# A change to a kernel

A Trainium2 kernel in Tile for eight cores. Each change is traced through the code before it is run; then its result is given, and at the end why.

## The inputs

From the reference program:

~~~python
D_MODEL = 1024
BATCH = 1
SEQ = 512
DEPTH = 2
GRID_W = 64
CTX_LEN = 256
CONV_WIDTH = 512
CONV_TAPS = 3
HG_WIDTH = 512
HG_HEADS = 4
HG_HEAD_DIM = HG_WIDTH // HG_HEADS
MIX_WIDTH = CONV_WIDTH + HG_WIDTH
PROJ_WIDTH = 3 * CONV_WIDTH + 5 * HG_WIDTH
PROJ_SPLITS = (CONV_WIDTH, 2 * CONV_WIDTH, 3 * CONV_WIDTH, 3 * CONV_WIDTH + HG_WIDTH, 3 * CONV_WIDTH + 2 * HG_WIDTH, 3 * CONV_WIDTH + 3 * HG_WIDTH, 3 * CONV_WIDTH + 4 * HG_WIDTH)
CTX_STATE_LO = 3 * CONV_WIDTH + HG_WIDTH
CTX_STATE_HI = 3 * CONV_WIDTH + 4 * HG_WIDTH
CHUNK = 16
N_GROUPS = 4
EXPERTS_PER_GROUP = 8
N_EXPERTS = N_GROUPS * EXPERTS_PER_GROUP
TOP_K = 2
D_EXPERT = 512
ROUTE_BLOCK = 128
N_MOD = 6
NORM_EPS = 1e-6
kernel_name = 'hybrid_conv_hgrn2_hmoe_dit'
_first_inputs = setup_float32
_narrow_inputs = setup_float32
~~~

The reference program's inputs, by name, type and shape, before any split over the cores:

~~~text
x: bfloat16 [1, 512, 1024]
c: bfloat16 [1, 1024]
ctx: bfloat16 [1, 256, 1024]
c_ctx: bfloat16 [1024]
norm_w: bfloat16 [2, 2, 1024]
w_ada: bfloat16 [2, 1024, 6144]
b_ada: bfloat16 [2, 6144]
w_in: bfloat16 [2, 1024, 4096]
conv_w: bfloat16 [2, 3, 512]
conv_norm_w: bfloat16 [2, 512]
hg_lb: bfloat16 [2, 2, 512]
hg_norm_w: bfloat16 [2, 128]
w_out: bfloat16 [2, 1024, 1024]
w_rg: bfloat16 [2, 1024, 4]
b_rg: bfloat16 [2, 4]
w_re: bfloat16 [2, 1024, 32]
b_re: bfloat16 [2, 32]
w_e_gu: bfloat16 [2, 32, 1024, 1024]
w_e_down: bfloat16 [2, 32, 512, 1024]
final_norm_w: bfloat16 [1024]
~~~

## The kernel

This version passes the check below. Parts that the changes do not touch are left out, as marked.

~~~python
import numpy as np
import ml_dtypes
import concourse.bass as bass
from concourse import mybir
F32 = mybir.dt.float32
BF = mybir.dt.bfloat16
U32 = mybir.dt.uint32
I32 = mybir.dt.int32
ACT = mybir.ActivationFunctionType
ALU = mybir.AluOpType
AX = mybir.AxisListType
DBG = None
NC = 8
GROUP = [list(range(NC))]
EPS = 1e-6
LOG_FLOOR = 2e-9
LEVELS = (64, 32, 16, 8)
NSET = 6
def input_shard_spec():
    A = ("core_a", "core_b", "hbm")
    return {
        "x": (None, A, None),
        "ctx": (None, A, None),
        "w_ada": (None, None, A),
        "b_ada": (None, A),
        "conv_w": (None, None, A),
        "hg_lb": (None, None, A),
        "w_e_gu": (None, A, None, None),
        "w_e_down": (None, A, None, None),
    }
def _const_tables():
# ... lines 32 to 34 left out
    W = np.zeros((n, 2, NSET, n), np.float32)
# ... lines 36 to 46 left out
    wo = np.zeros((n, 2, n), np.float32)
    wo[:, 0] = tau > t
    wo[:, 1] = tau < t
    ident = np.eye(n, dtype=np.float32)
# ... lines 51 to 65 left out
C_W = 0
C_WO = C_W + 2 * NSET * 128
C_SU = C_WO + 256
C_IOTA = C_SU + 128
C_MASK = C_IOTA + 128
C_ONES = C_MASK + 96
C_M128 = C_ONES + 128
C_CM = C_M128 + 128
C_END = C_CM + 128
R_FN = 0
R_HG = 8
R_CN = 10
R_LB = 18
R_CV = 20
R_C, R_CC, R_BA, R_NW = 0, 8, 16, 28
def kernel(tc, ins, outs):
    nc = tc.nc
    pid = nc.partition_id()
    out = outs[0]
    V, S, G, T = nc.vector, nc.scalar, nc.gpsimd, nc.tensor
    def dbg(name, ap):
        if DBG is None:
            return
        sh = list(ap.shape)
        d = nc.dram_tensor("dbg_" + name, sh, ap.dtype)
        DBG.append("dbg_" + name)
        nc.sync.dma_start(out=d.ap() if hasattr(d, "ap") and callable(getattr(d, "ap")) else d[tuple(slice(None) for _ in sh)], in_=ap)
    from contextlib import ExitStack
    with ExitStack() as es:
        ET = mybir.EngineType
# ... lines 96 to 100 left out
        class _Cur:
            def tile(self, *a, **k):
                return self.cur.tile(*a, **k)
# ... lines 104 to 108 left out
        def ps(shape, dt=F32, name="ps"):
            return pp.tile(shape, dt, name=name, tag="ps")
        vca = ipool.tile([60, 128], BF, name="vca")
        vec = cpool.tile([32, 128], BF, name="vec")
        ca = cpool.tile([128, 256], BF, name="ca")
        cb = cpool.tile([128, C_END], BF, name="cb")
        xin = ipool.tile([96, 1024], BF, name="xin")
        ta, tb = _const_tables()
        cadram = nc.inline_tensor(ta, name="catab")
        cdram = nc.inline_tensor(tb, name="ctab")
        wada0 = ipool.tile([128, 8, 768], BF, name="wada0")
# ... lines 120 to 130 left out
        hdram = nc.inline_tensor(np.array([[1.0, 0.0]] * 4 + [[0.0, 1.0]] * 4, np.float32), name="hvtab")
        hv01 = cpool.tile([64, 2], F32, name="hv01")
        ident = ca[:, 0:128]
        ones = cb[:, C_ONES:C_ONES + 128]
        def load_win(l, gate=None):
            w = wpool.tile([128, 8, 640], BF, name="win", tag="win")
            if gate is not None:
                gate(w[:, 0, 128:129])
            src = ins["w_in"][l].rearrange("(kt p) c -> p kt c", p=128)
            for dst, sec in ((128, 4), (192, 5), (0, 3), (64, 3), (384, 0), (448, 7), (512, 1), (576, 2)):
                nc.sync.dma_start(out=w[:, :, dst:dst + 64], in_=src[:, :, bass.ds(pid * 64 + sec * 512, 64)])
            nc.sync.dma_start(out=w[:, :, 256:384], in_=src[:, :, bass.ds((pid // 2) * 128 + 6 * 512, 128)])
            return w
        def load_wout(l, gate=None):
            wr = wpool.tile([128, 4, 1024], BF, name="wor", tag="wor")
            wc = wpool.tile([128, 4, 1024], BF, name="woc", tag="woc")
            if gate is not None:
                gate(wc[:, 0, 0:1])
            nc.sync.dma_start(out=wc[:], in_=ins["w_out"][l, 0:512, :].rearrange("(r p) d -> p r d", p=128))
            nc.sync.dma_start(out=wr[:], in_=ins["w_out"][l, 512:1024, :].rearrange("(h p) d -> p h d", p=128))
            wr36 = wpool.tile([128, 8, 36], BF, name="wr36", tag="wr36")
            nc.sync.dma_start(out=wr36[:, :, 0:4], in_=ins["w_rg"][l].rearrange("(kt p) c -> p kt c", p=128))
            nc.sync.dma_start(out=wr36[:, :, 4:36], in_=ins["w_re"][l].rearrange("(kt p) c -> p kt c", p=128))
            wrf = wpool.tile([128, 8, 36], F32, name="wrf", tag="wrf")
            brf = wpool.tile([128, 36], BF, name="brf", tag="brf")
            nc.sync.dma_start(out=brf[:, 0:4], in_=ins["b_rg"][l:l + 1, :].broadcast_to([128, 4]))
            nc.sync.dma_start(out=brf[:, 4:36], in_=ins["b_re"][l:l + 1, :].broadcast_to([128, 32]))
            return wr, wc, wrf, brf, wr36
        def load_expert(l, e, p, gate=None):
            gu = p.tile([128, 8, 1024], BF, name="gu", tag="gu", bufs=3 if p is epool else 1)
            dn = p.tile([128, 4, 1024], BF, name="dn", tag="dn", bufs=3 if p is epool else 1)
            if gate is not None:
                gate(gu[:, 0, 0:1])
            for h in range(2):
                nc.sync.dma_start(out=gu[:, 4 * h:4 * h + 4, :], in_=ins["w_e_gu"][l, e, 512 * h:512 * h + 512].rearrange("(kt p) c -> p kt c", p=128))
            nc.sync.dma_start(out=dn[:], in_=ins["w_e_down"][l, e].rearrange("(kt p) c -> p kt c", p=128))
            return gu, dn
        win = [load_win(0), None]
        nc.sync.dma_start(out=cb[:], in_=cdram[:, :])
        nc.sync.dma_start(out=hv01[:], in_=hdram[bass.ds(pid, 1), :].broadcast_to([64, 2]))
        nc.sync.dma_start(out=vec[R_FN:R_FN + 8, :], in_=ins["final_norm_w"].rearrange("(a p) -> a p", p=128))
        nc.sync.dma_start(out=vec[R_HG:R_HG + 2, :], in_=ins["hg_norm_w"][:, :])
        nc.sync.dma_start(out=vec[R_CN:R_CN + 8, :], in_=ins["conv_norm_w"].rearrange("l (r p) -> (l r) p", p=128))
        nc.sync.dma_start(out=vec[R_LB:R_LB + 2, :].rearrange("l (d c) -> l d c", d=2), in_=ins["hg_lb"].rearrange("d l c -> l d c"))
        nc.sync.dma_start(out=vec[R_CV:R_CV + 6, 0:64], in_=ins["conv_w"].rearrange("l t c -> (l t) c"))
        vap = ps([128, 60], BF)
        T.transpose(vap[:], vca[:], ca[0:60, 0:60])
        vat = cpool.tile([128, 60], F32, name="vat")
        V.tensor_copy(vat[:], vap[:])
        sc = cpool.tile([128, 8, 2], BF, name="sc")
        S.activation(sc[:], vat[:, R_C:R_C + 16].rearrange("p (v k) -> p k v", v=2), ACT.Silu)
        def ada(l, w):
            mine = cpool.tile([128, 12], F32, name="mine", tag="mine", bufs=2)
            p_ = ps([128, 6, 2])
            for j in range(6):
                for kt in range(8):
                    T.matmul(p_[:, j, :], lhsT=w[:, kt, j * 128:j * 128 + 128], rhs=sc[:, kt, :], start=(kt == 0), stop=(kt == 7))
            V.tensor_tensor(mine[:].rearrange("p (j v) -> p j v", v=2), p_[:], vat[:, R_BA + 6 * l:R_BA + 6 * l + 6].unsqueeze(2).broadcast_to([128, 6, 2]), op=ALU.add)
            return mine
        allm = [cpool.tile([128, 8, 12], F32, name="allm", tag="allm%d" % l) for l in range(2)]
        xT = cpool.tile([128, 8, 96], F32, name="xT")
# ... lines 192 to 195 left out
        epst = cpool.tile([128, 1], F32, name="epst")
        V.memset(epst[:], EPS)
        mine0 = ada(0, wada0)
        with tc.collective(replica_groups=GROUP, shared_outs=[allm[0][:]], sems=1) as cc:
            (recv,) = cc.sems
            inc = cc.remote_dma_broadcast_einops(allm[0][:], mine0[:], remote_sem=recv, repeat="R p f -> S p R f")
            cc.wait_inc(recv, inc, acquire=[allm[0][:]])
        init_es.close()
        def expand(l):
            al = allm[l][:].rearrange("p r (j v) -> p (r j) v", v=2)
            mods = {m: al[:, 8 * m:8 * m + 8, :] for m in (2, 5)}
            for i, (ms, mc) in enumerate(((0, 1), (3, 4))):
                a1 = cpool.tile([128, 8, 2], F32, name="a1", tag="a1_%d" % i, bufs=2)
                nw = vat[:, R_NW + 16 * l + 8 * i:R_NW + 16 * l + 8 * i + 8].unsqueeze(2).broadcast_to([128, 8, 2])
                V.scalar_tensor_tensor(a1[:], al[:, 8 * mc:8 * mc + 8, :], 1.0, nw, op0=ALU.add, op1=ALU.mult)
                mods["A%d" % i] = a1[:]
                mods["B%d" % i] = al[:, 8 * ms:8 * ms + 8, :]
            return mods
        def halves(nt):
            return [(0, 0, 64)] + ([(1, 64, 96)] if nt == 96 else [])
        def mtt(dst, src, mod, nt, op, k0=0, k1=8):
            for v, c0, c1 in halves(nt):
                V.tensor_tensor(dst[:, :, c0:c1], src[:, :, c0:c1], mod[:, k0:k1, v:v + 1].broadcast_to([128, k1 - k0, c1 - c0]), op=op)
        def rstd_of(ssps, dst):
            lnv = pool.tile(list(dst.shape), F32, name="lnv", tag="lnv%d" % dst.shape[-1])
            S.activation(lnv[:], ssps, ACT.Ln, bias=epst[0:dst.shape[0], :])
            S.activation(dst, lnv[:], ACT.Exp, scale=-0.5)
        def norm_stats(nt):
            S.preload_act_table_set("natural_log_exp_and_others")
            sq = pool.tile([128, 8, nt], BF, name="sq", tag="sq")
            S.activation(sq[:], xT[:, :, 0:nt], ACT.Square)
            p_ = ps([128, nt])
            for dt in range(8):
                T.matmul(p_[:], lhsT=ca[:, 128:256], rhs=sq[:, dt, :], start=(dt == 0), stop=(dt == 7))
            r = pool.tile([128, nt], F32, name="rstd", tag="rstd%d" % nt)
            rstd_of(p_[:], r[:])
            return r
        def normmod(mods, i, nt, dst, dstb):
            xn = pool.tile([128, 8, nt], F32, name="xn", tag="xn")
            r = norm_stats(nt)
            mtt(xn[:], xT[:, :, 0:nt], mods["A%d" % i], nt, ALU.mult)
            if i == 0:
                S.preload_act_table_set("silu_and_others")
            V.tensor_tensor(xn[:], xn[:], r[:].unsqueeze(1).broadcast_to([128, 8, nt]), op=ALU.mult)
            if dst is not None:
                mtt(dst, xn[:], mods["B%d" % i], nt, ALU.add)
                S.copy(dstb, dst)
            else:
                mtt(dstb, xn[:], mods["B%d" % i], nt, ALU.add)
        def mixer(l, every, mid):
            last = l == 1
            w = win[l]
            ntk = 64 if last else 96
            groups = ("lat",) if last else ("lat", "ctx")
            send = pool.tile([128, 8, 2, ntk], BF, name="send", tag="send")
            def tok_rhs(g, kt):
                return every[0][:, kt] if g == "lat" else every[1][:, kt]
            def tile_lhs(ti, kt):
                if ti < 4:
                    return every[0][:, kt, 2 * ti:2 * ti + 2, :]
                return every[1][:, kt, 4 * (ti - 4):4 * (ti - 4) + 4, :]
            lgf = pool.tile([128, 6, 128], BF, name="lgf", tag="lgf")
            kt_ = pool.tile([128, 6, 128], BF, name="ktok", tag="ktok")
            vt_ = pool.tile([128, 6, 128], BF, name="vtok", tag="vtok")
            th = pool.tile([128, 6, 128], F32, name="th", tag="th")
# ... lines 261 to 278 left out
            qc = pool.tile([128, 768], BF, name="qc", tag="qc")
            kc = pool.tile([128, 768], BF, name="kc", tag="kc")
            gpos = {"lat": (0, 512), "ctx": (512, 256)}
            for g in groups:
                o, n = gpos[g]
                p_ = ps([128, n])
                for kt in range(8):
                    T.matmul(p_[:], lhsT=w[:, kt, 128:256], rhs=tok_rhs(g, kt), start=(kt == 0), stop=(kt == 7))
                S.activation(kc[:, o:o + n], p_[:], ACT.Tanh, scale=0.5)
                if last:
                    V.tensor_scalar(kc[:, o:o + n], kc[:, o:o + n], lbv[:, 1:2], lbv[:, 2:3], op0=ALU.mult, op1=ALU.add)
                else:
                    V.tensor_scalar(kc[:, o:o + n], kc[:, o:o + n], -0.5, 0.5, op0=ALU.mult, op1=ALU.add)
# ... lines 292 to 294 left out
                sq = pool.tile([128, n], F32, name="sigq", tag="sigq")
                S.activation(sq[:], p_[:], ACT.Tanh, scale=0.5)
                V.scalar_tensor_tensor(qc[:, o:o + n], sq[:], 1.0, p_[:], op0=ALU.add, op1=ALU.mult)
            for g in groups:
                o, n = gpos[g]
                p1 = ps([128, n])
                for kt in range(8):
                    T.matmul(p1[:], lhsT=w[:, kt, 384:512], rhs=tok_rhs(g, kt), start=(kt == 0), stop=(kt == 7))
                p2 = ps([128, n])
                for kt in range(8):
                    T.matmul(p2[:], lhsT=w[:, kt, 512:640], rhs=tok_rhs(g, kt), start=(kt == 0), stop=(kt == 7))
                c0, c1 = (0, 64) if g == "lat" else (64, 96)
                sg = pool.tile([128, n], F32, name="sigg", tag="sigq")
                S.activation(sg[64:128, :], p1[64:128, :], ACT.Tanh, scale=0.5)
                V.scalar_tensor_tensor(send[64:128, :, 0, c0:c1], sg[64:128, :].rearrange("p (r t) -> p r t", r=8), 1.0, p1[64:128, :].rearrange("p (r t) -> p r t", r=8), op0=ALU.add, op1=ALU.mult)
                bgs = pool.tile([64, n], BF, name="bgs", tag="bgs")
                S.activation(bgs[:], p1[0:64, :], ACT.Copy)
                hvs = pool.tile([64, n], F32, name="hvs", tag="hvs")
                S.activation(hvs[:], p2[64:128, :], ACT.Copy)
                pc = ps([64, n])
                if g == "lat":
                    V.tensor_tensor(upl[:, 1:9, 1:65], p2[0:64, :].rearrange("p (r t) -> p r t", r=8), hvs[:].rearrange("p (r t) -> p r t", r=8), op=ALU.mult)
# ... lines 317 to 320 left out
                for i, (ap, di) in enumerate(taps):
                    T.matmul(pc[:], lhsT=dgs[l][:, di, :], rhs=ap, start=(i == 0), stop=(i == len(taps) - 1))
                V.tensor_tensor(send[0:64, :, 0, c0:c1], pc[:].rearrange("p (r t) -> p r t", r=8), bgs[:].rearrange("p (r t) -> p r t", r=8), op=ALU.mult)
            mid()
            big = pool.tile([128, 6144], BF, name="big", tag="big")
            S.preload_act_table_set("natural_log_exp_and_others")
            S.activation(lgf[:], th[:], ACT.Ln, scale=1.0 if last else 0.5)
            E = big[:, 0:3072].rearrange("p (s t c) -> p s t c", t=6, s=4)
            ED = big[:, 3072:4608].rearrange("p (a t c) -> p a t c", a=2, t=6)
            EI = big[:, 4608:5376].rearrange("p (t c) -> p t c", t=6)
            KO = big[:, 5376:6144].rearrange("p (t c) -> p t c", t=6)
            tiles = (0, 1, 2, 3) if last else (0, 1, 2, 3, 4, 5)
            for ti in tiles:
                pl = ps([128, 512])
                pd = ps([128, 256])
# ... lines 336 to 350 left out
            dch = pool.tile([128, 6], F32, name="dch", tag="dch")
            S.activation(dch[:], pt[:], ACT.Exp)
            eo = pool.tile([128, 6, 128], BF, name="eo", tag="eo")
            for d in range(2):
                p_ = ps([128, 6, 64])
                T.matmul(p_[:], lhsT=cb[:, C_WO + d * 128:C_WO + d * 128 + 128], rhs=lgf[:, :, d * 64:d * 64 + 64], start=True, stop=True)
                S.activation(eo[:, :, d * 64:d * 64 + 64], p_[:], ACT.Exp)
            V.tensor_tensor(KO, eo[:], kt_[:], op=ALU.mult)
            Sb = pool.tile([128, 6, 128], BF, name="Sb", tag="Sb")
            if not last:
                G.memset(Sb[0:64, 4, :], 0.0)
                G.memset(Sb[64:128, 5, :], 0.0)
            stp = None
            for i in range(5):
# ... lines 365 to 367 left out
                st = pool.tile([128, 128], F32, name="st", tag="st", bufs=3)
# ... lines 369 to 377 left out
            QD = pool.tile([128, 768], BF, name="QD", tag="QD")
            KD = pool.tile([128, 768], BF, name="KD", tag="KD")
            QI = pool.tile([128, 768], BF, name="QI", tag="QI")
            for g in groups:
# ... lines 382 to 386 left out
                    def half(ap, par):
                        return ap.rearrange("p t (b two h) -> p (t b) two h", two=2, h=H)[:, :, par, :]
# ... lines 389 to 412 left out
                c3 = pool.tile([128, 3, nt, 32], F32, name="c3", tag="c3")
                c1 = pool.tile([128, nt, 32], F32, name="c1", tag="c1")
# ... lines 415 to 419 left out
                P = pool.tile([128, nt, 128], BF, name="P", tag="P")
# ... lines 421 to 433 left out
        def combine(l, rx, wo, mods, nt):
            wr, wc, wrf, brf, wr36 = wo
            V.tensor_copy(wrf[:], wr36[:])
            o = pool.tile([128, 4, nt], F32, name="osum", tag="osum")
            rv = rx[:].rearrange("p (h two) a t -> p h two a t", two=2)
            V.tensor_tensor(o[:], rv[:, :, 0, 1, 0:nt], rv[:, :, 1, 1, 0:nt], op=ALU.add)
            sqo = pool.tile([128, 4, nt], BF, name="sqo", tag="sqo")
            S.activation(sqo[:], o[:], ACT.Square)
            sqc = pool.tile([128, 8, nt], BF, name="sqc", tag="sqc")
            S.activation(sqc[0:64], rx[0:64, :, 0, 0:nt], ACT.Square)
            p_ = ps([128, 4, nt])
            T.matmul(p_[:], lhsT=cb[:, C_M128:C_M128 + 128], rhs=sqo[:], start=True, stop=True)
            p2 = ps([64, nt])
            for r in range(8):
                T.matmul(p2[:], lhsT=cb[0:64, C_CM:C_CM + 64], rhs=sqc[0:64, r, :], start=(r == 0), stop=(r == 7))
            rso = pool.tile([128, 4, nt], F32, name="rso", tag="rso")
            rsc = pool.tile([64, nt], F32, name="rsc", tag="rsc")
            rstd_of(p_[:], rso[:])
            rstd_of(p2[:], rsc[:])
            yr = pool.tile([128, 4, nt], BF, name="yr", tag="yr")
            yc = pool.tile([128, 4, nt], BF, name="yc", tag="yc")
            V.tensor_tensor(o[:], o[:], rso[:], op=ALU.mult)
            V.scalar_tensor_tensor(yr[0:64], o[0:64], vt[0:64, R_HG + l:R_HG + l + 1], rv[64:128, :, 0, 0, 0:nt], op0=ALU.mult, op1=ALU.mult)
            V.scalar_tensor_tensor(yr[64:128], o[64:128], vt[64:128, R_HG + l:R_HG + l + 1], rv[64:128, :, 1, 0, 0:nt], op0=ALU.mult, op1=ALU.mult)
            for b in range(2):
                V.tensor_tensor(yc[64 * b:64 * b + 64], rv[0:64, :, b, 0, 0:nt], rsc[:].unsqueeze(1).broadcast_to([64, 4, nt]), op=ALU.mult)
            for hf in range(2):
                p_ = ps([128, 4, 128])
                for j in range(4):
                    dt = hf * 4 + j
                    for r in range(4):
                        T.matmul(p_[:, j, 0:nt], lhsT=wc[:, r, dt * 128:dt * 128 + 128], rhs=yc[:, r, :], start=(r == 0), stop=False)
                    for h in range(4):
                        T.matmul(p_[:, j, 0:nt], lhsT=wr[:, h, dt * 128:dt * 128 + 128], rhs=yr[:, h, :], start=False, stop=(h == 3))
                tm = pool.tile([128, 4, nt], F32, name="tm", tag="tm", bufs=2)
                mtt(tm[:], p_[:, :, 0:nt], mods[2], nt, ALU.mult, hf * 4, hf * 4 + 4)
                V.tensor_tensor(xT[:, hf * 4:hf * 4 + 4, 0:nt], xT[:, hf * 4:hf * 4 + 4, 0:nt], tm[:], op=ALU.add)
        iota32 = cpool.tile([128, 32], F32, name="iota32")
        Lg = cpool.tile([128, 8], F32, name="Lg")
        V.memset(Lg[:], -3e38)
        def route(l, h2f, wo, nt, hs):
# ... lines 475 to 478 left out
            Le = pool.tile([nt, 32], F32, name="Le", tag="Le")
            V.tensor_tensor(Lg[0:nt, 0:4], p_[:, 0:4], brf[0:nt, 0:4], op=ALU.add)
            V.tensor_tensor(Le[:], p_[:, 4:36], brf[0:nt, 4:36], op=ALU.add)
            g8 = pool.tile([nt, 8], F32, name="g8", tag="g8")
            gi = pool.tile([nt, 8], U32, name="gi", tag="gi")
            V.max(g8[:], Lg[0:nt, :])
            V.max_index(gi[:], g8[:], Lg[0:nt, :])
            sm = pool.tile([nt, 16], F32, name="sm", tag="sm")
            V.tensor_copy(sm[:, 0:1], gi[:, 0:1])
            V.tensor_scalar(sm[:, 1:2], g8[:, 0:1], -1.0, None, op0=ALU.mult)
            eg = pool.tile([nt, 4], F32, name="eg", tag="eg")
            S.activation(eg[:], Lg[0:nt, 0:4], ACT.Exp, bias=sm[:, 1:2], accum_out=sm[:, 2:3])
            V.reciprocal(sm[:, 3:4], sm[:, 2:3])
            oh = pool.tile([nt, 4], F32, name="oh", tag="oh")
            V.tensor_scalar(oh[:], iota32[0:nt, 0:4], sm[:, 0:1], -1e30, op0=ALU.not_equal, op1=ALU.mult)
            Lm = pool.tile([nt, 4, 8], F32, name="Lm", tag="Lm")
            V.tensor_tensor(Lm[:], Le[:].rearrange("p (g e) -> p g e", g=4), oh[:].unsqueeze(2).broadcast_to([nt, 4, 8]), op=ALU.add)
            m8 = pool.tile([nt, 8], F32, name="m8", tag="m8")
            mi = pool.tile([nt, 8], U32, name="mi", tag="mi")
# ... lines 498 to 507 left out
            ga = pool.tile([nt, 32], F32, name="ga", tag="ga")
            gb = pool.tile([nt, 32], F32, name="gb", tag="gb")
# ... lines 510 to 512 left out
        iotap = cpool.tile([128, 1], F32, name="iotap")
        io32 = cb[:, C_IOTA:C_IOTA + 128]
        NS = 3
        def plan(l, gall, nt, mp):
            mg = pool.tile([nt, 8, 4], F32, name="mg", tag="mg")
            V.tensor_copy(mg[:], gall[:, :, bass.ds(pid * 4, 4)])
            sel = pool.tile([nt, 8, 4], BF, name="sel", tag="sel")
# ... lines 520 to 527 left out
            ci = pool.tile([128, 4], I32, name="ci", tag="ci")
            V.tensor_scalar(ci[:], pcn[:], 127.0, None, op0=ALU.add)
            V.tensor_scalar(ci[:], ci[:], 7, None, op0=ALU.arith_shift_right)
            xe = pool.tile([128, 4], F32, name="xe", tag="xe")
            V.tensor_scalar(xe[:], ci[:], -1.0, 0.0, op0=ALU.add, op1=ALU.max)
            bend = pool.tile([128, 5], F32, name="bend", tag="bend")
# ... lines 534 to 536 left out
            em = pool.tile([128, 3, 16], F32, name="em", tag="em")
            for e in range(3):
                V.tensor_scalar(em[:, e, :], io32[:, 0:16], bend[:, e + 1:e + 2], None, op0=ALU.is_ge)
            ireg = mp.tile([128, 32], I32, name="ireg", tag="ireg")
            bf = pool.tile([128, 16], F32, name="bf", tag="bf")
# ... lines 542 to 550 left out
            nm = pool.tile([128, 4], F32, name="nm", tag="nm")
# ... lines 552 to 556 left out
            pos = pool.tile([nt, 8, 4], F32, name="pos", tag="pos")
            V.tensor_copy(pos[:], pz[:])
            pd = pool.tile([nt, 8, 4], I32, name="pd", tag="pd")
            V.tensor_copy(pd[:], pz[:])
            V.tensor_scalar(pd[:], pd[:], 7, None, op0=ALU.arith_shift_right)
            pdf = pool.tile([nt, 8, 4], F32, name="pdf", tag="pdf")
# ... lines 563 to 567 left out
            spill = pool.tile([nt, 8, 4], F32, name="spill", tag="spill")
            V.tensor_scalar(spill[:], pdf[:], 0.0, None, op0=ALU.is_gt)
            off = pool.tile([nt, 4], F32, name="off", tag="off")
            V.tensor_tensor(off[:], bend[0:nt, 0:4], io32[0:nt, 0:4], op=ALU.subtract)
            V.tensor_scalar(off[:], off[:], 3.0, None, op0=ALU.add)
            blk = pool.tile([nt, 8, 4], F32, name="blk", tag="blk")
# ... lines 574 to 576 left out
            B = pool.tile([nt, 8, 4, 128], BF, name="Boh", tag="Boh")
            posb = pool.tile([nt, 32], BF, name="posb", tag="posb")
# ... lines 579 to 582 left out
            A = pool.tile([nt, 32, 4, 16], BF, name="Aoh", tag="Aoh")
# ... lines 584 to 590 left out
            tf = mp.tile([128, 4, 16], F32, name="tf", tag="tf")
            V.tensor_copy(tf[:], pt[:].rearrange("p (a b) -> p a b", b=16))
            tk = pool.tile([128, 16], F32, name="tk", tag="tk")
            V.tensor_tensor(tk[:], tf[:, 0, :], tf[:, 1, :], op=ALU.add)
            tok = mp.tile([128, 16], U32, name="tok", tag="tok")
            V.tensor_copy(tok[:], tk[:])
            dum = pool.tile([128, 1], F32, name="dum", tag="dum")
            V.tensor_scalar(dum[:], iotap[:], float(8 * nt), None, op0=ALU.add)
            un = pool.tile([128, 16], F32, name="un", tag="un")
            V.tensor_scalar(un[:], tf[:, 3, :], 0.0, dum[:], op0=ALU.is_equal, op1=ALU.mult)
            sidx = mp.tile([128, 16], U32, name="sidx", tag="sidx")
            V.tensor_tensor(sidx[:], un[:], tk[:], op=ALU.add)
            return tok, sidx, tf[:, 2, :], ireg
        def gather(h2d, tokc):
            xr = pool.tile([128, 1024], BF, name="xr", tag="rows", bufs=5)
            G.indirect_dma_start(out=xr[:], out_offset=None, in_=h2d[:, :], in_offset=bass.IndirectOffsetOnAxis(ap=tokc, axis=0))
            p_ = ps([128, 8, 128], BF)
            for k in range(8):
                T.transpose(p_[:, k, :], xr[:, k * 128:k * 128 + 128], ident)
            return p_
        def scatter(part, sidc, Y):
            G.indirect_dma_start(out=part[:, :], out_offset=bass.IndirectOffsetOnAxis(ap=sidc, axis=0), in_=Y[:], in_offset=None, compute_op=ALU.add)
        def block(l, h2d, part, tokc, sidc, gate, gu, dn):
            p_ = gather(h2d, tokc)
            xs = pool.tile([128, 8, 128], BF, name="yb", tag="rows", bufs=5)
# ... lines 616 to 621 left out
            ht = pool.tile([128, 4, 512], BF, name="hT", tag="hT")
# ... lines 623 to 629 left out
            Y = pool.tile([128, 1024], BF, name="Y", tag="rows", bufs=5)
# ... lines 631 to 636 left out
        def moe(l, h2d, part, tabs, nt, ex, done, mp, gathered):
# ... lines 638 to 644 left out
            def dyn(eng, e, ap):
                return ap.shape_from_register(eng.shape_register(e))
            xs = pool.tile([128, 4, 8, 512], BF, name="xs", tag="xs")
            sa = [pool.tile([128, 512], BF, name="sa", tag="sa%d" % i) for i in range(2)]
            su = [pool.tile([128, 512], BF, name="su", tag="su%d" % i) for i in range(2)]
# ... lines 650 to 658 left out
            def scat(j, src):
                p_ = ps([128, 8, 128], BF)
                for k in range(8):
                    T.transpose(p_[:, k, :], src[:, k, :], ident)
                Y = pool.tile([128, 1024], BF, name="Y", tag="rows", bufs=5)
                pf_ = p_[:].rearrange("p k c -> p (k c)")
                S.activation(Y[:, 0:512], pf_[:, 0:512], ACT.Copy, scale=gate[:, j:j + 1])
                V.tensor_scalar(Y[:, 512:1024], pf_[:, 512:1024], gate[:, j:j + 1], None, op0=ALU.mult)
                scatter(part, sidx[:, j:j + 1], Y)
            def up(e):
                gu, dn = ex[e]
                hT = pool.tile([128, 4, 512], BF, name="hT", tag="hT")
# ... lines 671 to 680 left out
            def down(e, hT):
                gu, dn = ex[e]
                for dt in range(8):
                    py = ps([128, 512])
                    for ft in range(4):
                        T.matmul(dyn(T, e, py[:]), lhsT=dn[:, ft, dt * 128:dt * 128 + 128], rhs=dyn(T, e, hT[:, ft, :]), start=(ft == 0), stop=(ft == 3))
                    if dt % 2:
                        S.activation(dyn(S, e, xs[:, e, dt, :]), dyn(S, e, py[:]), ACT.Copy)
                    else:
                        V.tensor_copy(dyn(V, e, xs[:, e, dt, :]), dyn(V, e, py[:]))
                done(e)
# ... lines 692 to 696 left out
            for j in range(4, 4 + NS):
                yb = pool.tile([128, 8, 128], BF, name="yb", tag="rows", bufs=5)
# ... lines 699 to 701 left out
            with tc.For_i(0, nx) as i:
                ev = nc.values_load(ireg[0:1, bass.ds(i + 16 + NS, 1)], engines=(ET.SP,), min_val=0, max_val=3)
                gu = mp.tile([128, 8, 1024], BF, name="gu", tag="gu")
                dn = mp.tile([128, 4, 1024], BF, name="dn", tag="dn")
# ... lines 706 to 708 left out
                t1 = pool.tile([128, 1], U32, name="t1", tag="t1")
                s1 = pool.tile([128, 1], U32, name="s1", tag="s1")
                g1 = pool.tile([128, 1], F32, name="g1", tag="g1")
# ... lines 712 to 715 left out
        QL = cpool.tile([128, 4, 6, 128], BF, name="QL")
        KL = cpool.tile([128, 4, 6, 128], BF, name="KL")
        G.memset(QL[:], 0.0)
        G.memset(KL[:], 0.0)
        upl = cpool.tile([64, 10, 66], BF, name="upl")
        upc = cpool.tile([64, 258], BF, name="upc")
        G.memset(upl[:], 0.0)
        G.memset(upc[:], 0.0)
        vt = cpool.tile([128, 32], F32, name="vt")
        rofc = [cpool.tile([128, 32], BF, name="rofc", tag="rofc%d" % l) for l in range(2)]
        zt0 = cpool.tile([128, 1024], BF, name="zt")
        lbv = cpool.tile([128, 3], F32, name="lbv")
        lbrow = cpool.tile([128, 2, 128], F32, name="lbrow")
        def after(dep):
            return lambda ap: V.tensor_copy(ap[0:1] if dep.shape[0] == 1 else ap, dep)
        for l in range(2):
            last = l == 1
            nt = 64 if last else 96
            mods = expand(l)
            with tc.sbuf_pool(name="mix%d" % l, bufs=1) as pool.cur:
                hb = pool.tile([128, 8, 96], BF, name="hb", tag="hb")
                normmod(mods, 0, 96, None, hb[:])
                evl = pool.tile([128, 8, 8, 64], BF, name="evl", tag="evl")
                evc = pool.tile([128, 8, 8, 32], BF, name="evc", tag="evc")
                every = (evl, evc)
                with tc.collective(replica_groups=GROUP, shared_outs=[evl[:], evc[:]], sems=1) as cc:
                    (recv,) = cc.sems
                    inc = cc.remote_dma_broadcast_einops(evl[:], hb[:, :, 0:64], remote_sem=recv, repeat="R p k t -> S p k R t")
                    inc += cc.remote_dma_broadcast_einops(evc[:], hb[:, :, 64:96], remote_sem=recv, repeat="R p k t -> S p k R t")
                    cc.wait_inc(recv, inc, acquire=[evl[:], evc[:]])
                if l == 0:
                    V.tensor_copy(iota32[:], cb[:, C_IOTA:C_IOTA + 32])
                    for l_, n_ in ((0, 96), (1, 64)):
                        V.tensor_scalar(rofc[l_][:].rearrange("p (r e) -> p r e", e=4), iota32[:, 0:8].unsqueeze(2).broadcast_to([128, 8, 4]), float(n_), None, op0=ALU.mult)
# ... lines 750 to 756 left out
                    lbd = pool.tile([128, 1], F32, name="lbd", tag="lbd")
                    V.tensor_tensor(lbd[:], vt[:, R_LB + 1:R_LB + 2], vt[:, R_LB:R_LB + 1], op=ALU.subtract)
                    lbt = pool.tile([128, 1], F32, name="lbt", tag="lbt")
# ... lines 760 to 763 left out
                    onesf = pool.tile([128, 128], F32, name="onesf", tag="onesf")
                    V.memset(onesf[:], 1.0)
                    for j in range(2):
                        dg = pool.tile([128, 128], F32, name="dg", tag="dg")
# ... lines 768 to 771 left out
                    def conv_diags(l):
                        cw = cpool.tile([64, 7], F32, name="cw", tag="cw%d" % l)
                        w0 = vt[0:64, R_CV + 3 * l:R_CV + 3 * l + 1]
                        w1 = vt[0:64, R_CV + 3 * l + 1:R_CV + 3 * l + 2]
                        w2 = vt[0:64, R_CV + 3 * l + 2:R_CV + 3 * l + 3]
                        V.tensor_scalar(cw[:, 0:1], w0, hv01[:, 0:1], None, op0=ALU.mult)
                        V.tensor_scalar(cw[:, 1:2], w2, hv01[:, 0:1], None, op0=ALU.mult)
                        V.tensor_scalar(cw[:, 2:3], w0, hv01[:, 1:2], None, op0=ALU.mult)
                        V.tensor_scalar(cw[:, 3:4], w2, hv01[:, 1:2], None, op0=ALU.mult)
                        V.tensor_copy(cw[:, 4:5], w1)
                        V.tensor_copy(cw[:, 5:6], w0)
                        V.tensor_copy(cw[:, 6:7], w2)
                        dgs = cpool.tile([64, 7, 64], BF, name="dgs", tag="dgs%d" % l)
                        for i in range(7):
                            V.tensor_scalar(dgs[:, i, :], ca[0:64, 0:64], cw[:, i:i + 1], None, op0=ALU.mult)
                        return dgs
                    dgs = [conv_diags(0), conv_diags(1)]
                    wada1 = pool.tile([128, 6144], BF, name="wada1", tag="big")
# ... lines 790 to 798 left out
                wr, wc = wo[0:2]
                for r in range(4):
                    V.tensor_scalar(wc[:, r, :], wc[:, r, :], vt[:, R_CN + 4 * l + r:R_CN + 4 * l + r + 1], None, op0=ALU.mult)
                dbg("evl%d" % l, evl[:])
                dbg("evc%d" % l, evc[:])
                def mid():
                    if l == 0:
                        mine.append(ada(1, wada1))
                mine = []
                send = mixer(l, every, mid)
                if l == 0:
                    mine1 = mine[0]
                    h2d, part = [], []
                    for l_, n_ in ((0, 96), (1, 64)):
                        h2d.append(nc.dram_tensor("h2d%d" % l_, [8 * n_, 1024], BF))
                        part.append(nc.dram_tensor("part%d" % l_, [8 * n_ + 128, 1024], BF))
                rx = pool.tile([128, 8, 2, nt], BF, name="rx", tag="rx")
                with tc.collective(replica_groups=GROUP, shared_outs=[rx[:]], sems=1) as cc:
                    (recv,) = cc.sems
                    inc = cc.remote_dma_broadcast_einops(rx[:].rearrange("p r a t -> p r (a t)"), send[:].rearrange("p r a t -> p r (a t)"), remote_sem=recv, rearrange="R p S f -> S p R f")
                    cc.wait_inc(recv, inc, acquire=[rx[:]])
                dbg("rx%d" % l, rx[:])
                if l == 0:
                    G.memset(zt0[:], 0.0)
                def zero(l_, n_):
                    nc.sync.dma_start(out=part[l_][:, :].rearrange("(a p) f -> p a f", p=128), in_=zt0[:].unsqueeze(1).broadcast_to([128, (8 * n_ + 128) // 128, 1024]))
                if l == 0:
# ... lines 826 to 829 left out
                    win[1] = load_win(1)
# ... lines 831 to 836 left out
            with tc.sbuf_pool(name="rt%d" % l, bufs=1) as pool.cur:
                wo_ = wo
                h2f = pool.tile([128, 8, nt], F32, name="h2f", tag="h2f")
                h2b = pool.tile([128, 8, nt], BF, name="h2b", tag="h2b")
                normmod(mods, 1, nt, h2f[:], h2b[:])
                hs = pool.tile([nt, 1024], BF, name="hs", tag="hs")
# ... lines 843 to 846 left out
                gm = pool.tile([nt, 32], BF, name="gm", tag="gm")
                gall = pool.tile([nt, 8, 32], BF, name="gall", tag="gall")
                route(l, h2f, wo_, nt, gm)
                S.preload_act_table_set("silu_and_others")
                with tc.collective(replica_groups=GROUP, shared_outs=[hd[:, :], gall[:]] + ([allm[1][:]] if l == 0 else []), sems=3) as cc:
                    i1 = cc.remote_dma_broadcast_einops(hd[:, :], hs[:], remote_sem=cc.sems[0], repeat="R p f -> S (R p) f")
                    i2_ = cc.remote_dma_broadcast_einops(gall[:], gm[:], remote_sem=cc.sems[1], repeat="R p f -> S p R f")
                    if l == 0:
                        i3 = cc.remote_dma_broadcast_einops(allm[1][:], mine1[:], remote_sem=cc.sems[2], repeat="R p f -> S p R f")
                    cc.wait_inc(cc.sems[1], i2_, acquire=[gall[:]])
                    cc.wait_inc(cc.sems[0], i1, acquire=[hd[:, :]])
                    if l == 0:
                        cc.wait_inc(cc.sems[2], i3, acquire=[allm[1][:]])
                ex.append(load_expert(l, 3, mp, gate=after(gall[0:1, 0, 0:1])))
                tabs = plan(l, gall, nt, mp)
            with tc.sbuf_pool(name="blk%d" % l, bufs=1) as pool.cur:
                def gathered(dep):
                    if l == 0:
                        nwo.append(load_wout(1, gate=after(dep)))
                def done(e):
                    if l == 0 and e == 0:
                        nxt.append(load_expert(1, e, epool))
# ... lines 869 to 876 left out
                rf = mp.tile([128, 8, 1024], BF, name="rf", tag="gu")[0:nt]
                with tc.collective(replica_groups=GROUP, shared_outs=[rf], sems=1) as cc:
                    (recv,) = cc.sems
                    inc = cc.remote_dma_broadcast_einops(rf, pt_[0:8 * nt, :], remote_sem=recv, rearrange="R (S p) f -> S p R f")
                    cc.wait_inc(recv, inc, acquire=[rf])
                for hf in range(2):
                    p_ = ps([128, 4, nt])
# ... lines 884 to 887 left out
                    tm = pool.tile([128, 4, nt], F32, name="tm", tag="tm", bufs=2)
# ... lines 889 to 895 left out
        xn = pool.tile([128, 8, 64], F32, name="xn", tag="xn")
        V.tensor_tensor(xn[:], xT[:, :, 0:64], r[:].unsqueeze(1).broadcast_to([128, 8, 64]), op=ALU.mult)
        yb = pool.tile([128, 8, 64], BF, name="yb", tag="yb")
        V.tensor_tensor(yb[:], xn[:], vt[:, R_FN:R_FN + 8].unsqueeze(2).broadcast_to([128, 8, 64]), op=ALU.mult)
        p_ = ps([64, 8, 128], BF)
        for dt in range(8):
            T.transpose(p_[:, dt, :], yb[:, dt, :], ident)
        ys = pool.tile([64, 1024], BF, name="ys", tag="ys")
        S.copy(ys[:], p_[:].rearrange("p k c -> p (k c)"))
        ya = pool.tile([64, 8, 1024], BF, name="ya", tag="ya")
        with tc.collective(replica_groups=GROUP, shared_outs=[ya[:]], sems=1) as cc:
            (recv,) = cc.sems
            inc = cc.remote_dma_broadcast_einops(ya[:], ys[:], remote_sem=recv, repeat="R p f -> S p R f")
            cc.wait_inc(recv, inc, acquire=[ya[:]])
        nc.sync.dma_start(out=out[0].rearrange("(r p) d -> p r d", p=64), in_=ya[:])
~~~

## The check

Each version is built for the chip and then run in the instruction-level simulator with its race detector on. The run must end, and the outputs must be finite and agree with the reference within bounds. A version can fail by a data race, a semaphore race, a deadlock, NaN or inf, wrong values, a read of memory that it has not written, or a refusal by the build. The simulator fills memory that was never written with NaN and refuses most reads of bytes that still belong to an earlier tile. Tile gives a tile its slot at its first write; tiles of one tag take their slots in the order in which the code first writes them, while other ready work may be reordered; a deadlock over slots is found when the kernel is built.

## Change 1, to the kernel above

~~~diff
--- before.py
+++ after.py
@@ -137,10 +137,15 @@
             if gate is not None:
                 gate(w[:, 0, 128:129])
             src = ins["w_in"][l].rearrange("(kt p) c -> p kt c", p=128)
-            for dst, sec in ((128, 4), (192, 5), (0, 3), (64, 3), (384, 0), (448, 7), (512, 1), (576, 2)):
+            for dst, sec in ((128, 4), (192, 5)):
                 nc.sync.dma_start(out=w[:, :, dst:dst + 64], in_=src[:, :, bass.ds(pid * 64 + sec * 512, 64)])
             nc.sync.dma_start(out=w[:, :, 256:384], in_=src[:, :, bass.ds((pid // 2) * 128 + 6 * 512, 128)])
-            return w
+            def rest(gate=None):
+                if gate is not None:
+                    gate(w[:, 0, 0:1])
+                for dst, sec in ((0, 3), (64, 3), (384, 0), (448, 7), (512, 1), (576, 2)):
+                    nc.sync.dma_start(out=w[:, :, dst:dst + 64], in_=src[:, :, bass.ds(pid * 64 + sec * 512, 64)])
+            return w, rest
         def load_wout(l, gate=None):
             wr = wpool.tile([128, 4, 1024], BF, name="wor", tag="wor")
             wc = wpool.tile([128, 4, 1024], BF, name="woc", tag="woc")
@@ -165,14 +170,16 @@
                 nc.sync.dma_start(out=gu[:, 4 * h:4 * h + 4, :], in_=ins["w_e_gu"][l, e, 512 * h:512 * h + 512].rearrange("(kt p) c -> p kt c", p=128))
             nc.sync.dma_start(out=dn[:], in_=ins["w_e_down"][l, e].rearrange("(kt p) c -> p kt c", p=128))
             return gu, dn
-        win = [load_win(0), None]
-        nc.sync.dma_start(out=cb[:], in_=cdram[:, :])
-        nc.sync.dma_start(out=hv01[:], in_=hdram[bass.ds(pid, 1), :].broadcast_to([64, 2]))
-        nc.sync.dma_start(out=vec[R_FN:R_FN + 8, :], in_=ins["final_norm_w"].rearrange("(a p) -> a p", p=128))
-        nc.sync.dma_start(out=vec[R_HG:R_HG + 2, :], in_=ins["hg_norm_w"][:, :])
-        nc.sync.dma_start(out=vec[R_CN:R_CN + 8, :], in_=ins["conv_norm_w"].rearrange("l (r p) -> (l r) p", p=128))
-        nc.sync.dma_start(out=vec[R_LB:R_LB + 2, :].rearrange("l (d c) -> l d c", d=2), in_=ins["hg_lb"].rearrange("d l c -> l d c"))
-        nc.sync.dma_start(out=vec[R_CV:R_CV + 6, 0:64], in_=ins["conv_w"].rearrange("l t c -> (l t) c"))
+        win0, win0_rest = load_win(0)
+        win = [win0, None]
+        def late_loads():
+            nc.sync.dma_start(out=cb[:], in_=cdram[:, :])
+            nc.sync.dma_start(out=hv01[:], in_=hdram[bass.ds(pid, 1), :].broadcast_to([64, 2]))
+            nc.sync.dma_start(out=vec[R_FN:R_FN + 8, :], in_=ins["final_norm_w"].rearrange("(a p) -> a p", p=128))
+            nc.sync.dma_start(out=vec[R_HG:R_HG + 2, :], in_=ins["hg_norm_w"][:, :])
+            nc.sync.dma_start(out=vec[R_CN:R_CN + 8, :], in_=ins["conv_norm_w"].rearrange("l (r p) -> (l r) p", p=128))
+            nc.sync.dma_start(out=vec[R_LB:R_LB + 2, :].rearrange("l (d c) -> l d c", d=2), in_=ins["hg_lb"].rearrange("d l c -> l d c"))
+            nc.sync.dma_start(out=vec[R_CV:R_CV + 6, 0:64], in_=ins["conv_w"].rearrange("l t c -> (l t) c"))
         vap = ps([128, 60], BF)
         T.transpose(vap[:], vca[:], ca[0:60, 0:60])
         vat = cpool.tile([128, 60], F32, name="vat")
@@ -242,7 +249,7 @@
                 S.copy(dstb, dst)
             else:
                 mtt(dstb, xn[:], mods["B%d" % i], nt, ALU.add)
-        def mixer(l, every, mid):
+        def mixer(l, every, early, mid):
             last = l == 1
             w = win[l]
             ntk = 64 if last else 96
@@ -279,38 +286,42 @@
             qc = pool.tile([128, 768], BF, name="qc", tag="qc")
             kc = pool.tile([128, 768], BF, name="kc", tag="kc")
             gpos = {"lat": (0, 512), "ctx": (512, 256)}
+            tiles = (0, 1, 2, 3) if last else (0, 1, 2, 3, 4, 5)
+            nkc = 128 * len(tiles)
             for g in groups:
                 o, n = gpos[g]
-                p_ = ps([128, n])
-                for kt in range(8):
-                    T.matmul(p_[:], lhsT=w[:, kt, 128:256], rhs=tok_rhs(g, kt), start=(kt == 0), stop=(kt == 7))
-                S.activation(kc[:, o:o + n], p_[:], ACT.Tanh, scale=0.5)
-                if last:
-                    V.tensor_scalar(kc[:, o:o + n], kc[:, o:o + n], lbv[:, 1:2], lbv[:, 2:3], op0=ALU.mult, op1=ALU.add)
-                else:
-                    V.tensor_scalar(kc[:, o:o + n], kc[:, o:o + n], -0.5, 0.5, op0=ALU.mult, op1=ALU.add)
                 p_ = ps([128, n])
                 for kt in range(8):
                     T.matmul(p_[:], lhsT=w[:, kt, 0:128], rhs=tok_rhs(g, kt), start=(kt == 0), stop=(kt == 7))
                 sq = pool.tile([128, n], F32, name="sigq", tag="sigq")
                 S.activation(sq[:], p_[:], ACT.Tanh, scale=0.5)
                 V.scalar_tensor_tensor(qc[:, o:o + n], sq[:], 1.0, p_[:], op0=ALU.add, op1=ALU.mult)
+            pk = ps([128, 6, 128], BF)
+            for ti in tiles:
+                T.transpose(pk[:, ti, :], kt_[:, ti, :], ident)
+            V.tensor_copy(kc[:, 0:nkc], pk[:, 0:len(tiles), :].rearrange("p t c -> p (t c)"))
+            early()
+            bgt = {}
             for g in groups:
                 o, n = gpos[g]
                 p1 = ps([128, n])
                 for kt in range(8):
                     T.matmul(p1[:], lhsT=w[:, kt, 384:512], rhs=tok_rhs(g, kt), start=(kt == 0), stop=(kt == 7))
-                p2 = ps([128, n])
-                for kt in range(8):
-                    T.matmul(p2[:], lhsT=w[:, kt, 512:640], rhs=tok_rhs(g, kt), start=(kt == 0), stop=(kt == 7))
                 c0, c1 = (0, 64) if g == "lat" else (64, 96)
                 sg = pool.tile([128, n], F32, name="sigg", tag="sigq")
                 S.activation(sg[64:128, :], p1[64:128, :], ACT.Tanh, scale=0.5)
                 V.scalar_tensor_tensor(send[64:128, :, 0, c0:c1], sg[64:128, :].rearrange("p (r t) -> p r t", r=8), 1.0, p1[64:128, :].rearrange("p (r t) -> p r t", r=8), op0=ALU.add, op1=ALU.mult)
-                bgs = pool.tile([64, n], BF, name="bgs", tag="bgs")
-                S.activation(bgs[:], p1[0:64, :], ACT.Copy)
+                bgs = pool.tile([64, n], BF, name="bgs", tag="bgs" + g)
+                V.tensor_copy(bgs[:], p1[0:64, :])
+                bgt[g] = bgs
+            def conv(g):
+                o, n = gpos[g]
+                c0, c1 = (0, 64) if g == "lat" else (64, 96)
+                p2 = ps([128, n])
+                for kt in range(8):
+                    T.matmul(p2[:], lhsT=w[:, kt, 512:640], rhs=tok_rhs(g, kt), start=(kt == 0), stop=(kt == 7))
                 hvs = pool.tile([64, n], F32, name="hvs", tag="hvs")
-                S.activation(hvs[:], p2[64:128, :], ACT.Copy)
+                V.tensor_copy(hvs[:], p2[64:128, :])
                 pc = ps([64, n])
                 if g == "lat":
                     V.tensor_tensor(upl[:, 1:9, 1:65], p2[0:64, :].rearrange("p (r t) -> p r t", r=8), hvs[:].rearrange("p (r t) -> p r t", r=8), op=ALU.mult)
@@ -320,8 +331,7 @@
                     taps = [(upc[:, 1:257], 4), (upc[:, 0:256], 5), (upc[:, 2:258], 6)]
                 for i, (ap, di) in enumerate(taps):
                     T.matmul(pc[:], lhsT=dgs[l][:, di, :], rhs=ap, start=(i == 0), stop=(i == len(taps) - 1))
-                V.tensor_tensor(send[0:64, :, 0, c0:c1], pc[:].rearrange("p (r t) -> p r t", r=8), bgs[:].rearrange("p (r t) -> p r t", r=8), op=ALU.mult)
-            mid()
+                V.tensor_tensor(send[0:64, :, 0, c0:c1], pc[:].rearrange("p (r t) -> p r t", r=8), bgt[g][:].rearrange("p (r t) -> p r t", r=8), op=ALU.mult)
             big = pool.tile([128, 6144], BF, name="big", tag="big")
             S.preload_act_table_set("natural_log_exp_and_others")
             S.activation(lgf[:], th[:], ACT.Ln, scale=1.0 if last else 0.5)
@@ -329,7 +339,7 @@
             ED = big[:, 3072:4608].rearrange("p (a t c) -> p a t c", a=2, t=6)
             EI = big[:, 4608:5376].rearrange("p (t c) -> p t c", t=6)
             KO = big[:, 5376:6144].rearrange("p (t c) -> p t c", t=6)
-            tiles = (0, 1, 2, 3) if last else (0, 1, 2, 3, 4, 5)
+            conv("lat")
             for ti in tiles:
                 pl = ps([128, 512])
                 pd = ps([128, 256])
@@ -356,6 +366,9 @@
                 T.matmul(p_[:], lhsT=cb[:, C_WO + d * 128:C_WO + d * 128 + 128], rhs=lgf[:, :, d * 64:d * 64 + 64], start=True, stop=True)
                 S.activation(eo[:, :, d * 64:d * 64 + 64], p_[:], ACT.Exp)
             V.tensor_tensor(KO, eo[:], kt_[:], op=ALU.mult)
+            if not last:
+                conv("ctx")
+            mid()
             Sb = pool.tile([128, 6, 128], BF, name="Sb", tag="Sb")
             if not last:
                 G.memset(Sb[0:64, 4, :], 0.0)
@@ -726,6 +739,7 @@
         zt0 = cpool.tile([128, 1024], BF, name="zt")
         lbv = cpool.tile([128, 3], F32, name="lbv")
         lbrow = cpool.tile([128, 2, 128], F32, name="lbrow")
+        dgs = []
         def after(dep):
             return lambda ap: V.tensor_copy(ap[0:1] if dep.shape[0] == 1 else ap, dep)
         for l in range(2):
@@ -743,7 +757,7 @@
                     inc = cc.remote_dma_broadcast_einops(evl[:], hb[:, :, 0:64], remote_sem=recv, repeat="R p k t -> S p k R t")
                     inc += cc.remote_dma_broadcast_einops(evc[:], hb[:, :, 64:96], remote_sem=recv, repeat="R p k t -> S p k R t")
                     cc.wait_inc(recv, inc, acquire=[evl[:], evc[:]])
-                if l == 0:
+                def setup():
                     V.tensor_copy(iota32[:], cb[:, C_IOTA:C_IOTA + 32])
                     for l_, n_ in ((0, 96), (1, 64)):
                         V.tensor_scalar(rofc[l_][:].rearrange("p (r e) -> p r e", e=4), iota32[:, 0:8].unsqueeze(2).broadcast_to([128, 8, 4]), float(n_), None, op0=ALU.mult)
@@ -785,7 +799,10 @@
                         for i in range(7):
                             V.tensor_scalar(dgs[:, i, :], ca[0:64, 0:64], cw[:, i:i + 1], None, op0=ALU.mult)
                         return dgs
-                    dgs = [conv_diags(0), conv_diags(1)]
+                    dgs.extend([conv_diags(0), conv_diags(1)])
+                if l == 0:
+                    win0_rest(after(evc[:, 0, 0, 0:1]))
+                    late_loads()
                     wada1 = pool.tile([128, 6144], BF, name="wada1", tag="big")
                     after(evc[:, 0, 0, 0:1])(wada1[:, 0:1])
                     wada1 = wada1[:].rearrange("p (k c) -> p k c", k=8)
@@ -796,16 +813,19 @@
                     ex = [load_expert(l, e, epool) for e in range(3)]
                 else:
                     ex += [load_expert(l, e, epool, gate=after(evc[:, 0, 0, 0:1])) for e in (1, 2)]
-                wr, wc = wo[0:2]
-                for r in range(4):
-                    V.tensor_scalar(wc[:, r, :], wc[:, r, :], vt[:, R_CN + 4 * l + r:R_CN + 4 * l + r + 1], None, op0=ALU.mult)
                 dbg("evl%d" % l, evl[:])
                 dbg("evc%d" % l, evc[:])
+                def early():
+                    if l == 0:
+                        setup()
                 def mid():
                     if l == 0:
                         mine.append(ada(1, wada1))
+                    wc = wo[1]
+                    for r in range(4):
+                        V.tensor_scalar(wc[:, r, :], wc[:, r, :], vt[:, R_CN + 4 * l + r:R_CN + 4 * l + r + 1], None, op0=ALU.mult)
                 mine = []
-                send = mixer(l, every, mid)
+                send = mixer(l, every, early, mid)
                 if l == 0:
                     mine1 = mine[0]
                     h2d, part = [], []
@@ -827,7 +847,8 @@
                     V.memset(zt0[:, 0:1], 0.0)
                     zero(0, 96)
                     zero(1, 64)
-                    win[1] = load_win(1)
+                    win[1], r_ = load_win(1)
+                    r_()
                 combine(l, rx, wo, mods, nt)
                 dbg("xmid%d" % l, xT[:])
             moe_es = ExitStack()
@@ -902,9 +923,11 @@
             T.transpose(p_[:, dt, :], yb[:, dt, :], ident)
         ys = pool.tile([64, 1024], BF, name="ys", tag="ys")
         S.copy(ys[:], p_[:].rearrange("p k c -> p (k c)"))
-        ya = pool.tile([64, 8, 1024], BF, name="ya", tag="ya")
-        with tc.collective(replica_groups=GROUP, shared_outs=[ya[:]], sems=1) as cc:
-            (recv,) = cc.sems
-            inc = cc.remote_dma_broadcast_einops(ya[:], ys[:], remote_sem=recv, repeat="R p f -> S p R f")
-            cc.wait_inc(recv, inc, acquire=[ya[:]])
-        nc.sync.dma_start(out=out[0].rearrange("(r p) d -> p r d", p=64), in_=ya[:])
+        ya = pool.tile([64, 2, 8, 512], BF, name="ya", tag="ya")
+        with tc.collective(replica_groups=GROUP, shared_outs=[ya[:, h] for h in range(2)], sems=2) as cc:
+            incs = [cc.remote_dma_broadcast_einops(ya[:, h], ys[:, 512 * h:512 * h + 512], remote_sem=cc.sems[h], repeat="R p f -> S p R f") for h in range(2)]
+            for h in range(2):
+                cc.wait_inc(cc.sems[h], incs[h], acquire=[ya[:, h]])
+        ov = out[0].rearrange("(r p) (h d) -> h p r d", p=64, h=2)
+        nc.sync.dma_start(out=ov[0], in_=ya[:, 0])
+        nc.scalar.dma_start(out=ov[1], in_=ya[:, 1])
~~~

### Trace

1. Hunks in order.
   - `load_win`: sections 4, 5 and 6 load at once. The others move to `rest`, gated on `w[:, 0, 0:1]`.
   - `win0, win0_rest`, and `late_loads()` now holds the loads of `cb`, `hv01` and `vec`.
   - `mixer` takes `early`.
   - `kc` comes from transposes of `kt_` into `pk` (PSUM tag "ps").
   - The p2/conv part becomes `conv(g)`, with `bgs` under one tag per group.
   - `mid()` moves from before `big` to after the `KO` product.
   - `dgs = []`, and `setup()` is now called through `early`.
   - The `wc` scaling moves into `mid`.
   - `load_win(1)` is followed by `r_()`.
   - The final gather is in two halves over two semaphores, with one store on the scalar queue.

2. Win split. Are all columns of `w` written before they are read? Sections at 128, 192 and 256:384 are loaded first. `rest` writes 0, 64, 384, 448, 512 and 576, each 64 wide, so 0..640 is covered. `win0_rest(after(evc[:, 0, 0, 0:1]))` is called before `mixer`. Its gate copies one [128,1] element into `w[:, 0, 0:1]`, and the DMA to `w[:, :, 0:64]` overwrites it; Tile orders that write after write. For layer 1, `r_()` has no gate and follows at once. This closes.

3. Late loads. Does a printed line read `cb`, `hv01` or `vec` before `late_loads()`? `norm_stats` reads `ca[:, 128:256]`, the `vca` transpose reads `ca`, and `ada` reads `sc` and `vat`. The first printed `cb` reader is `iota32` inside `setup`, which runs from `early()` in `mixer`, after `late_loads()`. `hv01` is read in `conv_diags`, also inside `setup`. The lines that turn `vec` into `vt` are left out, but they sit inside the `setup` body.

4. `setup` as a function. Does the inner `dgs` shadow the list? `conv_diags` assigns its own local `dgs` and returns it, while `dgs.extend(...)` in `setup` only calls a method, so it reaches the kernel-level list. `mixer` reads `dgs[l]` in `conv`, called after `early()`. `vt` in the `wc` scaling is read in `mid`, also after `early()`. `lbv` was read only for the last layer in the printed lines. Closed for the printed names.

5. `kc` by transpose. `kt_[:, ti, :]` holds 128 tokens by 128 channels, and its transpose gives channels by tokens. `tile_lhs(ti)` takes ranks 2ti and 2ti+1 of 64 tokens, which are columns 128·ti on, matching `tok_rhs` order. Context tiles 4 and 5 take four ranks of 32 each, landing at 512 and 640. `pk` is 6·128·2 = 1536 bytes, within a 2 KiB bank, and the transpose output has the dtype of its input, which the Trainium skill's PSUM page allows. The evacuation copies 768 or 512 columns. The layer-1 bounds inside `kt_` are in left-out lines. No fault is visible.

6. `conv`. `bgt[g]` keeps "bgslat" and "bgsctx" alive separately, so `conv("ctx")` still finds its tile. `hvs` reuses one slot in order. VectorE copies `p2[64:128]` to partitions 0..63 of `hvs`, one PSUM input and an SBUF output. Nothing is left unordered here.

7. The move of `mid()`. Which tiles does it touch? `mine.append(ada(1, wada1))`, with `wada1 = pool.tile([128, 6144], BF, name="wada1", tag="big")`. In `mixer` there is `big = pool.tile([128, 6144], BF, name="big", tag="big")`. Both come from the pool opened as `tc.sbuf_pool(name="mix%d" % l, bufs=1)`, and neither call gives its own `bufs`. So tag "big" has one slot for two tiles.

8. Order of first writes on that slot. `wada1` is written first, by its gate `after(evc[:, 0, 0, 0:1])(wada1[:, 0:1])`, before `mixer`. `big` can be first written only after `wada1` is released, and that needs every accessor of `wada1`, including the 48 matmuls of `ada(1, wada1)`. Before the change, `mid()` stood above `big`, so those matmuls came first. Now `big` is written through E, ED, EI and `KO`, with `V.tensor_tensor(KO, eo[:], kt_[:], op=ALU.mult)` as a printed writer, all above `mid()`.

9. Could the scheduler lift the `ada` matmuls above the writes to `big`? Their data (`wada1`, `sc`) does not depend on `big`, so it is not a data cycle. But `ada` opens `p_ = ps([128, 6, 2])`, and every `ps` tile has tag "ps". Tiles of one tag are first written in code order, so this `p_` must come after every earlier `ps` tile.

10. Counting those earlier `ps` tiles for layer 0, after `big` is declared. `conv("lat")` takes `p2` and `pc`, which drain into `upl`, `hvs` and `send` without `big`. The loop over `tiles = (0, 1, 2, 3, 4, 5)` takes `pl` and `pd` each trip.
    - Trip ti=0: `pl` and `pd` get two banks and are filled by matmuls. Their reader is in left-out lines, but E (four sets), ED (two) and EI are views of `big` shaped by tile, and [128,512] and [128,256] match the four-set and two-set widths. Draining them therefore writes `big`, which must wait for its slot.
    - Trip ti=3: eight banks would be held at most, as PSUM has eight of 2 KiB per partition.
    - Trip ti=5: twelve `pl`/`pd` tiles would be needed before the `pt`, `eo` and `conv("ctx")` tiles, and only then the `p_` of `ada`.

11. The cycle. The drain of `pl` for ti=0 waits for the slot of `big`. That slot waits for the release of `wada1`, which waits for the `ada` matmuls. Those wait for a "ps" slot in turn behind twelve `pl`/`pd` tiles. Those tiles cannot all be placed in at most eight banks until `pl` drains. No semaphore value or reordering of other work breaks this. It is met on every schedule, when the build assigns slots.

12. Can layer 1 matter? There `mid` skips `ada` and no `wada1` exists, so only layer 0 is caught, and layer 0 is scheduled first.

13. `wc` scaling in `mid`. It writes `wo[1]` before `combine` reads `wc`, so order by tile tracking holds.

14. Final gather. `ya` is [64, 2, 8, 512], and each half is received under its own semaphore with its own `inc`. `ov[0]` is [64, 8, 512], equal to `ya[:, 0]`. The scalar queue may issue a plain DMA. No shared count is left to confuse.

15. Weighing. The splits, the transposed `kc` and the halved gather show no fault in the printed lines. The one certain failure is the single "big" slot, wanted by `big` while `wada1` still awaits `ada`, tied to the "ps" order. The exact drain lines are left out, but the views of `big` and the printed `KO` write leave little doubt. Forecast: a deadlock over slots, found when the kernel is built.

Verdict before the run: it deadlocks (chance of passing: 5 in 100).

### Result

The version deadlocked.

~~~text
concourse.bass_interp.DeadlockException: Deadlock detected!
Tile big_511 (needed by I-539, InstActivation from kernel.py::351) is waiting for a slot of tag 'big' (without tag= or offset=, a tile's tag is its name) of pool 'mix0' (bufs=1); all of that tag's slots are held by wada1_290.
Tile ps_573 (needed by I-575, InstMatmult from kernel.py::349) is waiting for a slot of tag 'ps' (without tag= or offset=, a tile's tag is its name) of pool 'ps' (bufs=8); all of that tag's slots are held by ps_533, ps_534, ps_543, ps_544, ps_553, ps_554, ps_563, ps_564.
If the tiles on a line above must be live at the same time, raise bufs= for their tag or give some of them another tag.
Core 0, ins I-540, InstActivation from kernel.py::352 deadlocked waiting for instruction I-539, InstActivation from kernel.py::351 to start in instruction I-540
Core 0, ins I-541, InstActivation from kernel.py::353 deadlocked waiting for instruction I-540, InstActivation from kernel.py::352 to start in instruction I-541
Core 0, ins I-542, InstActivation from kernel.py::354 deadlocked waiting for instruction I-541, InstActivation from kernel.py::353 to start in instruction I-542
Core 0, ins I-549, InstActivation from kernel.py::351 deadlocked waiting for instruction I-542, InstActivation from kernel.py::354 to start in instruction I-549
Core 0, ins I-550, InstActivation from kernel.py::352 deadlocked waiting for instruction I-549, InstActivation from kernel.py::351 to start in instruction I-550
Core 0, ins I-551, InstActivation from kernel.py::353 deadlocked waiting for instruction I-550, InstActivation from kernel.py::352 to start in instruction I-551
Core 0, ins I-552, InstActivation from kernel.py::354 deadlocked waiting for instruction I-551, InstActivation from kernel.py::353 to start in instruction I-552
Core 0, ins I-559, InstActivation from kernel.py::351 deadlocked waiting for instruction I-552, InstActivation from kernel.py::354 to start in instruction I-559
[cut]
~~~

## Trying a fix

Steps 7 to 11 found it: the message's big_511 waits for the one 'big' slot of 'mix0', held by wada1_290, and ps_573 waits behind eight held 'ps' tiles, ps_533 to ps_564. The matmuls of `ada` must be reached before `big`, so `mid()` moves there.

~~~diff
--- before.py
+++ after.py
@@ -333,4 +333,5 @@
                     T.matmul(pc[:], lhsT=dgs[l][:, di, :], rhs=ap, start=(i == 0), stop=(i == len(taps) - 1))
                 V.tensor_tensor(send[0:64, :, 0, c0:c1], pc[:].rearrange("p (r t) -> p r t", r=8), bgt[g][:].rearrange("p (r t) -> p r t", r=8), op=ALU.mult)
+            mid()
             big = pool.tile([128, 6144], BF, name="big", tag="big")
             S.preload_act_table_set("natural_log_exp_and_others")
@@ -369,5 +370,4 @@
             if not last:
                 conv("ctx")
-            mid()
             Sb = pool.tile([128, 6, 128], BF, name="Sb", tag="Sb")
             if not last:
~~~

With `mid()` above `big`, the `p_` of `ada` precedes every `pl` and `pd`, so its matmuls can end and free the slot of `wada1`. No tile is added, so space is unchanged. The `wc` scaling comes earlier, but still after `early()` has made `vt`, and before `combine`. The remaining risk is a fault the deadlock hid: the values of the transposed `kc`, left-out readers of `cb` or `w`, or the halved final gather. Chance of passing: 85 in 100.

The patched version passed the check.

The patched version passed, though it was not run on a chip, so the circle is gone. The patch cures the fault. It gives up the later place of the `ada` matmuls and of the `wc` scaling. Only `ada` reads `wada1`, so the scaling could have stayed below the `KO` product. The transposed `kc` and the halved final gather passed with the whole and were not tested alone.

## Why change 1 failed

The rule that decides the case is Tile's: a tile takes its slot at its first write, and tiles of one tag are first written in code order. A shared one-slot tag is therefore safe only if the last readers of the first tile can run before the second tile is written. Before the change, `mid()` stood directly above `big`, so the `ada` matmuls queued behind no PSUM tile that is drained into `big`.

On a chip. The build stops while the instructions are being ordered, so no program exists and nothing reaches a chip.

The trace in hindsight. The forecast was right, and steps 7 to 11 decided it. The layer-0 restriction in step 12 also holds, since `ada(1, wada1)` sits under `if l == 0`. Step 10 inferred from left-out lines that draining `pl` writes `big`; the message bears this out with an activation that needs `big_511`. Step 5 left the layer-1 bounds in `kt_` open; the patched version keeps that code and passes.

To carry over. When a call that last reads a tile is moved below the first write of a later tile of the same tag that must take its slot, check whether the reads can still run before that write, including the PSUM tiles they must queue behind.
